# A change to a kernel

A Trainium2 kernel in raw Bass. Each change is traced through the code before it is run; then its result is given, and at the end why.

## The inputs

From the reference program:

~~~python
D_MODEL = 2048
BATCH = 1
SEQ = 256
DEPTH = 1
N_MEM = 256
D_MIX = 2 * D_MODEL
D_SSD = D_MIX // 2
D_SC = D_MIX - D_SSD
SSD_HEADDIM = 64
SSD_HEADS = D_SSD // SSD_HEADDIM
SSD_GROUPS = 4
SSD_STATE = 128
SSD_CONV = 4
SSD_CHUNK = 256
D_XBC = D_SSD + 2 * SSD_GROUPS * SSD_STATE
DT_MIN = 1e-3
DT_MAX = 1e-1
SC_CONV = 3
SC_GROUPS = 16
XA_HEADS = 4
XA_HEADDIM = 128
D_XA = XA_HEADS * XA_HEADDIM
D_FF = ((8 * D_MODEL + 3 * 256 - 1) // (3 * 256)) * 256
NORM_EPS = 1e-5
D_IN_PROJ = D_SSD + D_XBC + SSD_HEADS + 3 * D_SC
IN_SPLITS = [D_SSD,
             D_SSD + D_XBC,
             D_SSD + D_XBC + SSD_HEADS,
             D_SSD + D_XBC + SSD_HEADS + D_SC,
             D_SSD + D_XBC + SSD_HEADS + 2 * D_SC]
D_MIX_2 = D_MODEL
D_POOL = D_MIX_2 // 4
D_HYENA = 3 * D_MIX_2 // 8
D_GMLP = D_MIX_2 - D_POOL - D_HYENA
POOL_WINDOWS = (2, 4, 8, 16)
N_POOL_GROUPS = len(POOL_WINDOWS)
POOL_GROUP_DIM = D_POOL // N_POOL_GROUPS
HYENA_GROUP_DIM = 128
CHUNK = 128
def setup_inputs(seed=0):
    out = dict(first_inputs(seed))
    for name, value in second_inputs(seed + 1).items():
        if name != "x":
            out[name + "_2"] = value
    return out
def setup_inputs(seed=0):
    import zlib
    import numpy as np
    out = dict(_drawn_inputs(seed))
    spreads = {}
    factors = {'ssd_conv_b': 3.171,
     'd_skip': 6.956,
     'ssd_norm': 4.543,
     'sc_norm': 4.616,
     'mem_norm': 8.0,
     'norm_xa': 8.0,
     'norm_ffn': 4.46,
     'pool_b_2': 6.734,
     'hy_short_b_2': 8.0,
     'hy_filt_freq1_2': 8.0,
     'hy_filt_freq2_2': 23.059,
     'gm_ln_g_2': 3.082,
     'gm_ln_b_2': 8.0,
     'ffn_conv_b_2': 5.179,
     'norm_ffn_2': 3.046}
    for name, (base, spread) in spreads.items():
        noise = np.random.default_rng([zlib.crc32(name.encode()), seed]).standard_normal(out[name].shape)
        drawn = base * np.exp(spread * noise) if base else spread * noise
        out[name] = __import__('jax').numpy.asarray(drawn.astype(out[name].dtype))
    for name, factor in factors.items():
        out[name] = (out[name] * factor).astype(out[name].dtype)
    return out
~~~

## The kernel

This version passes the check below. Parts that the changes do not touch are left out, as marked.

~~~python
import concourse.bass as bass
from concourse import mybir
F32 = mybir.dt.float32
F32R = mybir.dt.float32r
ALU = mybir.AluOpType
ACT = mybir.ActivationFunctionType
AX = mybir.AxisListType
D = 2048
FT = 44
UN = 1024
NRAW = 4
NW = 4
# ... lines 13 to 24 left out
for _n, _c in PARAMS:
# ... lines 26 to 30 left out
for _n, _c in [("X1", 8192), ("XG", 8192), ("wh", NW * UN), ("wl", NW * UN), ("A", 13824), ("raw", NRAW * UN), ("hT", 4096),
               ("T", 13 * 256), ("R", 6 * 264), ("RS", 512), ("par", NPAR), ("ident", 128), ("ones", 128), ("gg", 16)]:
# ... lines 33 to 37 left out
        self.n, self.kind, self.i, self.src, self.c = n, kind, i, src, c
        self.groups, self.X, self.w, self.kn, self.ph = groups, X, w, kn, ph
        self.pair = (n + (ph > 2)) % 2 if pair is None else pair
        self.before = self.behind = None
# ... lines 42 to 44 left out
    def wait_ge(self, sem, n):
        if self.passed.get(id(sem), 0) < n:
            self.e.wait_ge(sem, n)
            self.passed[id(sem)] = n
EVAC = ("k", "u", "c", "b", "bc", "xs", "z", "q", "gate", "up", "hv", "hx1", "hx0", "pool", "gu")
CONV = {"c": 3, "bc": 4, "xs": 4, "hv": 3, "hx1": 3, "hx0": 3, "gate2": 3, "up2": 3}
PATTERN = {2: "CCCCCSCC", 3: "SCSCSCSC"}
# ... lines 52 to 57 stand in the diff
        col = Col(len(cols), kind, i, src, c, list(groups), X, w, kn, ph, pair)
        col.before = ([None] + [d for d in cols if d.pair == col.pair])[-1]
        cols.append(col)
        if run:
            units.extend((col, g) for g in col.groups)
        return col
    side = [add("u", 0, "w_sc", 0, range(4), "1", 0, run=False), add("c", 0, "w_sc", 16, range(4), "1", 0, run=False),
            add("b", 0, "w_sc", 8, range(4), "1", 0, pair=2, run=False)]
    units.extend((col, g) for g in range(4) for col in side)
# ... lines 67 to 95 left out
    units.extend((col, 0) for col in wo[0:4])
    for g in range(4):
        units.extend((col, g) for col in side)
# ... lines 99 to 101 left out
    def group(q, ph):
        col = add("G", q, "w_gu", q - 2, (), "1", ph, w=512, pair=4, run=False)
        pattern = PATTERN.get(q, "SCSCSCSC")
        summed = iter(range(pattern.count("S")))
        plain = iter(range(pattern.count("S"), 8))
        for kind in pattern:
# ... lines 108 to 114 left out
    def ffn1(ph, wg, wu, wd, after):
# ... lines 116 to 118 left out
        for q in range(2, 2 + NG):
            col = group(q, ph)
# ... lines 121 to 128 left out
    def sums(c, chunk, ph, high=False):
        return add("t", c, "w_downp", c, [k // 2 for k in chunk[::2]], "F0", ph, w=512, kn=2, pair=c % 2 + 2 * high)
    def ffn2(ph, wg, wu, wd, after):
        done = 0
        for p in range(FT // 2):
            add("gate", 22 + p, wg, p, range(4), "1", ph)
# ... lines 135 to 146 stand in the diff
            add(kind, c, "w_in_2", base + c, range(4), "1", 3)
        if kind == "gv":
            add("gv", 0, "w_gv0", 0, range(8), "1", 3, w=512, kn=2)
            add("gv", 1, "w_gv1", 0, range(4), "1", 3)
# ... lines 151 to 155 left out
    for col in cols:
        mine = [u for u, (c, g) in enumerate(units) if c is col]
        col.first, col.last = mine[0], mine[-1]
    return cols, units
COLS, UNITS = columns()
# ... lines 161 to 167 stand in the diff
        n = len(what)
        if part(u) == "b":
            q = len(nth) // 4
            what += [(c.src, c.c, 2 * g[1]), (c.src, c.c, 2 * g[1] + 1)]
            assert n % NRAW < NRAW - 1
            slot.update({u: n + 1, u + 1: n, u + 2: n, u + 3: n})
# ... lines 174 to 185 stand in the diff
        return [("P2", (j, 0), 1), ("P4", (j, 1), 1), ("P3", (j, 0), 0), ("P8", (j, 1), 0)]
    return {"b": [("P3", ("S", 3), 0), ("P2", (2 * j + 1, 0), 1)],
            "a": [("P1", (2 * j, 0), 0)],
            "c": [("P5", ("S", 0), 0), ("P7", ("S", 2), 1)],
# ... lines 190 to 198 stand in the diff
def convs(col):
    return CONV.get(col.kind + "2" if col.kind in ("gate", "up") and col.ph == 4 else col.kind, 0)
def tables():
    ev = cv = rt = rd = 0
    EV, CV, RT, RD, prev = {}, {}, {}, {}, {}
    last = {}
    taken = {}
    for c in COLS:
        if c.kind in EVAC:
# ... lines 208 to 210 left out
        if c.kind == "r":
            rt += 2
# ... lines 213 to 219 stand in the diff
                          ("S", c.kind in ("c", "b", "bc", "xs", "gate", "up", "hx1", "pool", "gu") or (c.kind == "rn" and c.i))):
            if has:
                prev[what, c.n] = last.get((what, c.n % 2))
                last[what, c.n % 2] = c
        if c.kind in ("r", "rn"):
# ... lines 225 to 228 left out
EVN, CVN, RTN, RDN, PREV = tables()
U_OSC = [[c for c in COLS if c.src == "w_osc"][7].last, [c for c in COLS if c.src == "w_osc"][-1].last]
U_OSSD = [c for c in COLS if c.src == "w_ossd"][-1].last
U_X1 = [max(c.last for c in COLS if c.X == "1" and c.ph == ph) for ph in range(5)]
U_O = [c for c in COLS if c.src == "w_o"][-1].last
U_V = of("v")[0].last
# ... lines 235 to 245 stand in the diff
    def put(s, piece, i):
        at.setdefault(s, []).append((piece, i))
# ... lines 248 to 265 left out
    for c in GROUPS:
# ... lines 267 to 274 left out
        put(U_SUM[c.i] + 2, "gsum1", c)
        put(e + 1, "gsum2", c)
        put(e + 2, "gsum3", c)
        put(e + 2, "gsilu1", c)
# ... lines 279 to 284 stand in the diff
        put(step, "nsq", (0, p))
# ... lines 286 to 295 left out
    for st in range(2):
# ... lines 297 to 305 left out
    for c in COLS:
        e = c.last
        es = max(e + 1, {"u": 13, "c": 13, "b": 14, "hv": U_DOWN[0][-1].last + 8}.get(c.kind, 0))
        if c.kind in ("gate", "up"):
            es = max(es, U_O + 7 if c.ph == 2 else U_OUT2 + 7)
        if c.kind in EVAC:
# ... lines 312 to 332 left out
        if c.kind in ("bc", "xs"):
# ... lines 334 to 371 left out
        if c.kind == "rn":
# ... lines 373 to 379 left out
            if c.i == 7:
# ... lines 381 to 385 left out
                root(e + 4, ni, (0, 1, 1, 3 if ni == 4 else 2))
# ... lines 387 to 395 stand in the diff
                    put(e + 6, "nfin2b", 0)
                    put(e + 6, "nbc2", 0)
                    put(e + 7, "ntr2", 0)
# ... lines 399 to 405 stand in the diff
            if c.groups[0] == 16:
                put(e + 1, "hb", c)
# ... lines 408 to 418 stand in the diff
            s = of("q")[0].last
# ... lines 420 to 429 left out
        if c.kind == "up":
            if convs(c):
                put(es + 1, "conv", c)
            late = 3 if c.i == FT - 1 else 0
            if late:
                put(es + 3, "conv2", c)
            d = 1 + (c.ph == 4 or c.i > 0) + late
# ... lines 437 to 442 stand in the diff
            put(s + 6, "fw3", 0)
# ... lines 444 to 458 left out
        if c.kind in ("hv", "hx1", "hx0"):
# ... lines 460 to 510 left out
OTHER = {"nmm", "nmm2", "ntr", "ntr2", "snt", "bmm", "dt5", "cbm", "ssd0", "ssd3", "sn0", "fz1m", "fz2m", "fhm", "fkm", "ztm", "zfm", "zim",
         "gmm", "pool1", "att0", "att3", "htr", "gtr", "hb"}
# ... lines 513 to 519 stand in the diff
        if broken.get(a, set()) - {"bmm", "fhm"}:
            order += [TWOS if q == 0 else HEAD if q % 4 == 1 else EVEN for q in range(b - a)]
# ... lines 522 to 531 left out
def program(nc, T_):
# ... lines 533 to 544 left out
    XG = at("XG", 8192, F32R)
    Gf = at("Gf", 8192, F32, base="XG")
    raw = at("raw", NRAW * UN)
    wh = at("wh", NW * UN, F32R)
# ... lines 549 to 556 left out
    A = at("A", 13824)
    XM = at("XM", 13824, F32R, base="A")
    pguards = [nc.psum_tensor(f"ps{i}", [128, 512], F32) for i in range(8)]
    banks = [g.__enter__() for g in pguards]
# ... lines 561 to 565 left out
    hi, lo, mm, mm0, hbP = sem("hi"), sem("lo"), sem("mm"), sem("mm0"), sem("hbP")
    evA, evD, evS, cvA, cvV = (sem(n) for n in ("evA", "evD", "evS", "cvA", "cvV"))
    rA, rD, rP = sem("rA"), sem("rD"), sem("rP")
    mh, ml, x1h, x1l = sem("mh"), sem("ml"), sem("x1h"), sem("x1l")
    bsh, bsl, yh, yl, oh, ol, ph, pl, poh, pol, hoh, hol, guh, gul = (sem(n) for n in (
        "bsh", "bsl", "yh", "yl", "oh", "ol", "ph", "pl", "poh", "pol", "hoh", "hol", "guh", "gul"))
    sq, acc, fold, nmm, nsq, nv = (sem(n) for n in ("sq", "acc", "fold", "nmm", "nsq", "nv"))
    sq2, acc2, fold2, nmm2, fA, fv, hA, hP = (sem(n) for n in ("sq2", "acc2", "fold2", "nmm2", "fA", "fv", "hA", "hP"))
# ... lines 574 to 582 left out
    qk, sm, dv, ex, pt, ptc, pv = (sem(n) for n in ("qk", "sm", "dv", "ex", "pt", "ptc", "pv"))
    gs, pr = sem("gs"), sem("pr")
    fP, fV, fl, fsA, fsV = sem("fP"), sem("fV"), sem("fl"), sem("fsA"), sem("fsV")
    zm, zP, zA, zfP, zfA, zfV, zkV, zkG, ziP, ziV, hoV = (sem(n) for n in (
        "zm", "zP", "zA", "zfP", "zfA", "zfV", "zkV", "zkG", "ziP", "ziV", "hoV"))
# ... lines 588 to 595 stand in the diff
        return GD + sum(10 if U_SUM[d.i] else 2 for d in GROUPS[:c.i - 2])
    def P(name, i=0, p=128):
        return par[0:p, POFF[name] + i:POFF[name] + i + 1]
    def a_(off, n, p=128):
        return A[0:p, off:off + n]
    def tile(i, n=1):
        return Tt[:, 256 * i:256 * (i + n)]
    def EVb(c, i=0, n=1):
        return tile(2 * (c.n % 2) + i, n)
    def Sb(c, i=0, n=1):
        return tile(4 + 2 * (c.n % 2) + i, n)
# ... lines 607 to 609 left out
    def hp(q, st):
        return hT[:, 1024 * q + 512 * st:1024 * q + 512 * st + 512]
    def ocol(a, st, n=1):
        return vT[:, 160 + a + st:160 + a + st + n]
    gfin = lambda q: a_(4096 + 512 * q, 512)
    def bank(c, i):
        return banks[2 * c.pair + i]
# ... lines 617 to 630 left out
    Ts = Rt[:, 528:1056].rearrange("p (k n) -> p k n", k=2)[:, :, 3:259]
# ... lines 632 to 644 stand in the diff
        r, what = SLOT[u] % NRAW, part(u)
        if what == "c":
            return Tc
        if what == "d":
# ... lines 649 to 705 left out
    def kt_in(kt):
        return kt if kt < 8 else kt - 36
    def pl_in(kt):
        if kt < 8:
            return kt
        return 2 * (kt // 4) + kt % 4 // 2 + 4 if kt < FT else kt - FT + 8 + 2 * NG
# ... lines 712 to 775 left out
        return banks[4 if ni in (2, 4, 5) else 6]
# ... lines 777 to 791 left out
    def sync(e):
        w = Waits(e)
        def load(n):
            src, a, b = LOADS[n]
# ... lines 796 to 805 left out
        col, g = UNITS[0]
# ... lines 807 to 859 left out
        for st, waits, a, b in ((0, ((outA, 2),), 0, 2), (0, ((outV, 2),), 2, 4), (1, ((outV, 3),), 2, 3), (1, ((outA, 3),), 0, 1),
                                (1, ((outV, 4),), 3, 4)):
# ... lines 862 to 868 left out
    def tensor(e):
# ... lines 870 to 873 left out
        def group(u):
            c, (what, j) = UNITS[u]
            w.wait_ge(lo, halves(u))
# ... lines 877 to 884 stand in the diff
                    elif c.i == 2:
                        w.wait_ge(evD, EVN[GROUPS[0].n - (1 if key in ("P3", "P8") else 2)])
                    elif c.i == 3:
                        if key in ("P2", "P3", "P4", "P8"):
                            w.wait_ge(rD, RDN[GROUPS[0].n + (1 if key in ("P2", "P3") else 2)])
                        else:
                            w.wait_ge(pl, 10)
                    elif key in ("P2", "P3", "P4", "P8"):
                        w.wait_ge(gD, gD0(c) - (2 if U_SUM[c.i - 1] else 0))
                        w.wait_ge(pl, 8 + 2 * (c.i - 2))
                    else:
# ... lines 896 to 903 stand in the diff
                W1, W2 = (ring[:, o + 512 * half:o + 512 * half + 512] for ring in (wh, wl))
                e.matmul(b, xh, W1, start=u == first, stop=False)
                e.matmul(b, xh, W2, start=False, stop=False)
                t = e.matmul(b, xl, W1, start=False, stop=u == last)
# ... lines 908 to 918 stand in the diff
            if u == c.first and c.src == "w_o" and c.i in (1, 2):
                w.wait_ge(ol, 2 * c.i)
            elif u == c.first and c.before:
                p = c.before
                if p.kind == "v":
                    w.wait_ge(vc, 2 * p.i + 2)
                elif p.kind == "gv":
# ... lines 926 to 936 stand in the diff
                w.wait_ge(lo, halves(u))
            st, sp = u == c.first, u == c.last
            if c.src == "w_gv1":
                for kk in range(c.kn):
# ... lines 941 to 943 left out
                    b0 = (u % NW) * UN + kk * c.w
                    W1, W2 = wh[:, b0:b0 + 256], wl[:, b0:b0 + 256]
                    for i in range(2):
                        xh, xl = x[:, i * 128:i * 128 + 128], x[:, 256 + i * 128:384 + i * 128]
                        e.matmul(bank(c, i)[:, 0:256], xh, W1, start=st and kk == 0, stop=False)
# ... lines 949 to 965 stand in the diff
                    t.then_inc(mm0, 1)
            elif c.src == "w_o":
                for kk in [k for k in tiles if k < 4]:
                    X, kx, s, n = xtile(c, kk)
                    w.wait_ge(s, n)
                    xh, xl = X[:, kx * 512:kx * 512 + 256], X[:, kx * 512 + 256:kx * 512 + 512]
                    for i in range(2):
                        b0 = (u % NW) * UN + kk * 256 + 128 * i
# ... lines 974 to 976 left out
            else:
                order = ONE if c.w == 128 else ORDER[u]
                for kk, i, low in order:
# ... lines 980 to 983 left out
                    b0 = (u % NW) * UN + kk * c.w + 128 * i
# ... lines 985 to 999 left out
        def turn(dst, src, n=128, p=128):
            return e.transpose(dst, src, ident[0:p, 0:p])
        for s in STEPS:
# ... lines 1003 to 1020 left out
            for piece, i in PLAN[s]:
# ... lines 1022 to 1074 left out
                if piece == "htr":
# ... lines 1076 to 1078 left out
                    w.wait_ge(rD, RDN[RN[5][7].n])
                    if i > 1:
                        w.wait_ge(htA, 2 * i - 2)
                    for st in range(2):
# ... lines 1083 to 1089 stand in the diff
                    w.wait_ge(bsqV, j + 1)
                    if j > 1:
# ... lines 1092 to 1244 left out
    def scalar(e):
        w = Waits(e)
        def copy(out, in_, scale=1.0):
            return e.activation(out, in_, ACT.Copy, scale=scale)
# ... lines 1249 to 1254 left out
        for s in STEPS:
            for piece, i in PLAN[s]:
# ... lines 1257 to 1345 left out
                if piece == "nrs2":
                    w.wait_ge(nmm2, 2)
                    w.wait_ge(evS, EVN[[c for c in COLS if c.src == "w_up"][-1].n])
                    copy(rsb(3), banks[5][:, 256:512]).then_inc(fA, 1)
                if piece == "hscale":
                    w.wait_ge(x1l, 16 * 3 + i + 1)
                    w.wait_ge(sq, 8 * 4)
                    w.wait_ge(sq2, 16)
                    copy(hk(i), hk(i), P("norm_final", i)).then_inc(hA, 1)
                if piece == "hev":
                    q, st = i
# ... lines 1357 to 1383 stand in the diff
                        for q in range(2):
                            w.wait_ge(og, 2 * q + st + 1)
                            w.wait_ge(nv, 35 + 5 * st)
                            copy(a_(2048 * st + 512 * q, 512), hp(q, st), ocol(14, st)).then_inc(outA, 1)
                    w.wait_ge(outA, 4)
                    e.dma_start(T_["out"][:, 2560:3072], a_(2560, 512)).then_inc(d_out[2], 16)
                if piece == "vcopy":
                    w.wait_ge(*((mm, U_V + 1) if i else (mm0, 1)))
                    w.wait_ge(nv, 10)
                    copy(vv(i), bank(VC, i)[:, :], col_of(1, 4 + i, 1)).then_inc(vc, 1)
                if piece in ("ev", "res"):
                    w.wait_ge(mm, i.last + 1)
# ... lines 1396 to 1528 left out
                if piece == "gsilu":
                    for n in range(2):
                        if convs(i):
                            w.wait_ge(cvV, CVN[i.n] - 1 + n)
                        else:
                            w.wait_ge(evS, EVN[i.n] - 1 + n)
                        e.activation(Sb(i, n), Sb(i, n), ACT.Silu).then_inc(gs, 1)
                if piece == "sb0":
# ... lines 1537 to 1539 left out
                    if i:
                        w.wait_ge(sbV, SBV + 5 * i - 1)
                    for n in range(2):
                        w.wait_ge(x1l, 16 * 2 + 2 * i + n + 1)
                        copy(Rt[:, 264 * n + 3:264 * n + 259], hk(2 * i + n), P("norm_ffn", 2 * i + n)).then_inc(sbA, 1)
# ... lines 1545 to 1550 stand in the diff
                    if i.i == 2:
                        w.wait_ge(pl, 8)
                        w.wait_ge(nrs, 4)
                    copy(gU, gbank(i, "P1")[:, :]).then_inc(gE, 1)
                if piece == "gsilu1":
                    for h, buf in enumerate((gU, gW)):
                        if not U_SUM[i.i]:
                            w.wait_ge(mm, i.last + 1)
                            w.wait_ge(gT, GT + 2 * (i.i - 2))
                            w.wait_ge(pl, 8)
                            w.wait_ge(nrs, 4)
                            src = gbank(i, ("P2", "P4")[h])[:, :]
                        else:
                            w.wait_ge(gD, gD0(i) + 5 + h)
                            src = buf
# ... lines 1566 to 1572 left out
                if piece == "prodh":
                    for n in range(2):
                        kt = 2 * i.i + n
# ... lines 1576 to 1595 left out
                if piece == "fsplit":
                    w.wait_ge(fP, 8)
                    for q in range(2):
                        w.wait_ge(fV, 24 + 2 * i + q)
                        src = (dec[:, 768 * i:768 * i + 768], hf[:, 1536 * i:1536 * i + 768])[q]
# ... lines 1601 to 1643 left out
    def vector(e):
        w = Waits(e)
        def tt(out, a, b, op):
            return e.tensor_tensor(out, a, b, op)
        def ts(out, a, s1, s2, op0, op1=None):
            return e.tensor_scalar(out, a, s1, s2, op0, op1) if op1 is not None else e.tensor_scalar(out, a, s1, s2, op0)
        def stt(out, a, s1, b, op0, op1):
            return e.scalar_tensor_tensor(out, a, s1, b, op0, op1)
        for s in STEPS:
            for piece, i in PLAN[s]:
# ... lines 1654 to 1673 left out
                if piece == "td":
# ... lines 1675 to 1679 left out
                    w.wait_ge(tS, TS + 3 * q + 2)
                    tt(Td[:, 512:1024], raw[:, r + 512:r + 1024], Td[:, 0:512], ALU.subtract).then_inc(tS, 1)
                if piece == "sb1":
                    A11, A21, A12, A22 = (blk(n) for n in range(4))
                    S1, S2, S3, S4 = (blk(4 + n) for n in range(4))
                    w.wait_ge(sbA, SBA + 3 * i + 2)
                    w.wait_ge(sbV, SBV + 5 * i)
                    stt(S1, A21, -1.0, A22, ALU.mult, ALU.subtract).then_inc(sbV, 1)
                    tt(S3, A11, A21, ALU.subtract).then_inc(sbV, 1)
                    w.wait_ge(sbV, SBV + 5 * i + 1)
                    stt(S2, S1, -1.0, A11, ALU.mult, ALU.subtract).then_inc(sbV, 1)
                    w.wait_ge(sbV, SBV + 5 * i + 3)
                    tt(S4, A12, S2, ALU.subtract).then_inc(sbV, 1)
# ... lines 1693 to 1698 stand in the diff
                    tt(gV_, gU, gbank(i, "P6")[:, :], ALU.add).then_inc(gD, 1)
                    w.wait_ge(gD, d + 1)
                    tt(gW, gV_, gbank(i, "P7")[:, :], ALU.add).then_inc(gD, 1)
                if piece == "gsum1":
                    d = gD0(i)
                    w.wait_ge(gD, d + 2)
                    tt(gX, gW, gbank(i, "P5")[:, :], ALU.add).then_inc(gD, 1)
                    tt(gV_, gV_, gbank(i, "P5")[:, :], ALU.add).then_inc(gD, 1)
                if piece in ("gsum2", "gsum3"):
                    d = gD0(i)
                    w.wait_ge(mm, i.last + 1)
                    w.wait_ge(gD, d + 4)
# ... lines 1711 to 2019 left out
                if piece == "prod":
                    c = i
                    gate = COLS[c.n - 1]
                    for n in range(2):
                        kt = 2 * c.i + n
# ... lines 2025 to 2030 left out
                if piece == "prodl":
                    c = i
                    for n in range(2):
                        kt = 2 * c.i + n
# ... lines 2035 to 2078 left out
                if piece == "fsplit":
                    for q in range(2):
                        w.wait_ge(fsA, 4 + 2 * i + q)
                        w.wait_ge(fV, 24 + 2 * i + q)
                        src = (dec[:, 768 * i:768 * i + 768], hf[:, 1536 * i:1536 * i + 768])[q]
# ... lines 2084 to 2226 left out
                if piece == "tsum":
                    w.wait_ge(mm, i.last + 1)
                    first = not i.groups[0]
# ... lines 2230 to 2247 left out
                if piece == "ores":
                    c = i
                    w.wait_ge(mm, c.last + 1)
                    for st in range(2):
                        p = [d for d in U_DOWN[1] if d.c == c.c and d.n < c.n]
                        if p:
                            w.wait_ge(rD, RDN[p[-1].n] - 1 + st)
                        else:
                            w.wait_ge(htA, 2 * c.c + st + 1)
                        tt(hp(c.c, st), hp(c.c, st), bank(c, st)[:, :], ALU.add).then_inc(rD, 1)
# ... lines 2258 to 2265 stand in the diff
                    tt(ocol(8, 0, 2), ocol(0, 0, 2), ocol(2, 0, 2), ALU.add).then_inc(fv, 1)
                    w.wait_ge(fv, 9)
                    tt(ocol(8, 0, 2), ocol(8, 0, 2), ocol(4, 0, 2), ALU.add).then_inc(fv, 1)
                    w.wait_ge(fv, 10)
                    ts(ocol(8, 0, 2), ocol(8, 0, 2), MEAN, EPS[6], ALU.mult, ALU.add).then_inc(fv, 1)
# ... lines 2271 to 2276 stand in the diff
                        w.wait_ge(nv, t0 + 1)
# ... lines 2278 to 2281 left out
                        stt(u, y, v, y, ALU.mult, ALU.mult).then_inc(nv, 1)
                        w.wait_ge(nv, t0 + 4)
                        stt(y, u, 1.5, y, ALU.add, ALU.mult).then_inc(nv, 1)
# ... lines 2285 to 2291 stand in the diff
        e.memset(Rt[:, :], 0.0).then_inc(s_ones, 1)
        def add(out, a, b, op=ALU.add):
            return e.tensor_tensor(out, a, b, op)
        for s in STEPS:
            for piece, i in PLAN[s]:
                if piece == "nsq" and 0 < i[1] < 7:
# ... lines 2298 to 2300 left out
                    w.wait_ge(sq, 8 * no(ni) + p + 1)
# ... lines 2302 to 2306 left out
                if piece == "nsq2" and 0 < i < 7:
                    a0 = tile(10, 2)
                    w.wait_ge(sq2, 2 * i + 2)
                    w.wait_ge(acc2, i - 1)
                    add(a0, a0, EVb(RN[4][i], 0, 2)).then_inc(acc2, 1)
                    if i == 6:
                        w.wait_ge(acc2, 6)
                        add(a0[:, 0:256], a0[:, 0:256], a0[:, 256:512]).then_inc(acc2, 1)
                if piece == "hscale":
# ... lines 2316 to 2321 stand in the diff
                        w.wait_ge(cvV, CVN[p.n])
                    else:
                        w.wait_ge(s_ones, 2)
                    for n in range(2):
                        w.wait_ge(evS, EVN[i.n] - 1 + n)
                        add(Rb(i, n)[:, 3:259], Sb(i, n), Uo[n], ALU.mult).then_inc(cG, 1)
                if piece == "bmul":
                    for n in range(2):
                        w.wait_ge(evS, EVN[i.n] - 1 + n)
                        w.wait_ge(cvV, CVN[COLS[i.n - 1].n] - 1 + n)
                        if i.i:
                            w.wait_ge(bsl, 2 * i.i)
                        add(Vo[n], Sb(i, n), Co[n], ALU.mult).then_inc(bG, 1)
# ... lines 2335 to 2375 left out
def kernel(**inputs):
# ... lines 2377 to 2381 left out
    I = {k: np.asarray(v) for k, v in inputs.items()}
# ... lines 2383 to 2395 left out
    arr = {}
    arr["w_zx"] = pack(w_in[:, 0:5120])
    wd = np.zeros((2048, 128), f)
# ... lines 2399 to 2407 left out
        arr[n] = pack(I[n][0])
    for n in ("w_gate", "w_up"):
        arr[n] = pack(I[n][0][:, 0:1024])
    gu = np.stack([I[n][0][:, 1024:5632].reshape(16, 128, 9, 512) for n in ("w_up", "w_gate")], axis=3)
    arr["w_gu"] = np.ascontiguousarray(gu.transpose(2, 0, 1, 3, 4)).reshape(9, 16, 128, 1024)
    arr["w_in_2"] = pack(I["w_in_2"][0][:, 0:3584])
    arr["w_gv0"] = pack(I["w_in_2"][0][:, 3584:4096], 512, 2)
    arr["w_gv1"] = pack(I["w_in_2"][0][:, 4096:4352])
    arr["w_out_2"] = pack(I["w_out_2"][0])
# ... lines 2417 to 2422 stand in the diff
    arr["xT"] = fm(I["x"][0])
    arr["memT"] = fm(I["mem"][0])
    v = I["mem"][0]
    arr["mtok"] = np.ascontiguousarray(v.reshape(2, 128, 2048).transpose(1, 0, 2)).reshape(128, 4096)
# ... lines 2427 to 2457 left out
    tt = np.linspace(0.0, 1.0, 256, dtype=f)[:, None]
# ... lines 2459 to 2464 left out
    arr["f_w2"] = np.tile(arr["f_w2"], (1, 2))
# ... lines 2466 to 2477 left out
~~~

## The check

Each version is built for the chip and then run in the instruction-level simulator with its race detector on. The run must end, and the outputs must be finite and agree with the reference within bounds. A version can fail by a data race, a semaphore race, a deadlock, NaN or inf, wrong values, a read of memory that it has not written, or a refusal by the build. The simulator fills memory that was never written with NaN and refuses most reads of bytes that still belong to an earlier tile.

## Change 1, to the kernel above

~~~diff
--- before.py
+++ after.py
@@ -52,6 +52,8 @@
 NG = 9
 NS = 4
 SUMS_AT = (5, 8, 11, 18)
+DOWN = ["SCSC"] * 4 + ["CCSCSC"]
+SEVEN = [(1,2,)] * 4 + [(1,2,)]
 def columns():
     cols, units = [], []
     def add(kind, i, src, c, groups, X, ph, w=256, kn=4, pair=None, run=True):
@@ -135,12 +137,24 @@
             add("up", 22 + p, wu, p, range(4), "1", ph)
             while done < 4 and chunks[done][-1] < 2 * p:
                 turned("o", chunks[done], wd, ph)
+                seven(done, ph)
                 done += 1
         turned("o", chunks[4], wd, ph)
+        seven(4, ph)
         turned("on", chunks[5], wd, after)
     def turned(kind, chunk, wd, ph):
-        for c in range(4):
-            add(kind, c, wd, c, [k // 2 for k in chunk[::2]], "F1", ph, w=512, kn=2, pair=c if c > 1 else None)
+        for c in (2, 3):
+            add(kind, c, wd, c, [k // 2 for k in chunk[::2]], "F1", ph, w=512, kn=2, pair=2 if kind == "o" and c == 2 else 3 if kind == "o" and chunk[0] < 32 else None)
+    def seven(q, ph):
+        col = add("D", q, "w_downg", 0, (), "F1", ph, w=512, pair=5, run=False)
+        summed, plain = iter(SEVEN[q]), iter([p for p in range(len(DOWN[q])) if p not in SEVEN[q]])
+        for kind in DOWN[q]:
+            if kind == "S":
+                p = 4 * q + next(summed)
+                units.extend((col, (part, p)) for part in "bacd")
+            else:
+                p = 4 * q + next(plain)
+                units.extend((col, ("C", k)) for k in (2 * p, 2 * p + 1))
     ffn1(2, "w_gate", "w_up", "w_down", 3)
     for kind, base, n in (("hv", 8, 3), ("hx1", 5, 3), ("gv", 14, 0), ("hx0", 2, 3), ("pool", 0, 2), ("gu", 11, 3)):
         for c in range(n):
@@ -161,7 +175,7 @@
 NU = len(UNITS)
 def part(u):
     c, g = UNITS[u]
-    return g[0] if c.kind == "G" else None
+    return g[0] if c.kind in "GD" else None
 def loads():
     what, slot, free, nth = [], {}, [], {}
     for u, (c, g) in enumerate(UNITS):
@@ -174,12 +188,13 @@
             nth.update({v: q for v in range(u, u + 4)})
             free += [(u + 1, 3 * q + 1), (u + 1, 3 * q + 3)]
         elif part(u) in (None, "C"):
-            what.append((c.src, c.c, g[1] if c.kind == "G" else g - 9 if c.src == "w_down" else g))
+            what.append((c.src, c.c, g[1] if c.kind in "GD" else g - 9 if c.src == "w_down" else g))
             slot[u] = n
             free.append((u, 0))
     return what, slot, free, nth
 LOADS, SLOT, FREE, NTH = loads()
 GROUPS = [c for c in COLS if c.kind == "G"]
+SEVENS = [c for c in COLS if c.kind == "D"]
 def jobs(u):
     c, (what, j) = UNITS[u]
     if what == "C":
@@ -190,9 +205,9 @@
             "d": [("P6", ("S", 1), 0), ("P4", (2 * j + 1, 1), 1)]}[what]
 ENDS = {}
 for _u in range(NU):
-    if UNITS[_u][0].kind == "G":
+    if UNITS[_u][0].kind in "GD":
         for _key, _, _ in jobs(_u):
-            _c = UNITS[_u][0].i
+            _c = UNITS[_u][0].n
             ENDS[_c, _key] = (ENDS.get((_c, _key), (_u,))[0], _u)
 def of(kind):
     return [c for c in COLS if c.kind == kind]
@@ -213,7 +228,7 @@
             rd += 2
         if c.kind == "rn":
             rd += 2 if c.src == "w_o" else 4
-        if c.kind == "t" or c.kind in ("o", "on") and c.c < 2:
+        if c.kind in ("t", "o", "on"):
             rd += 2
         EV[c.n], CV[c.n], RT[c.n], RD[c.n] = ev, cv, rt, rd
         for what, has in (("EV", c.kind in EVAC or c.kind == "r" or (c.kind == "rn" and c.ph == 3)), ("R", convs(c)),
@@ -235,11 +250,15 @@
 U_O0 = [c for c in COLS if c.src == "w_o"][0].first
 U_DOWN = [[c for c in COLS if c.src in w] for w in (("w_downp", "w_down"), ("w_down_2",))]
 U_SUM = {c.i: max([u for u in range(c.first, c.last) if part(u) == "d"], default=None) for c in GROUPS}
+U_SEVEN = {c.i: max(u for u in range(c.first, c.last) if part(u) == "d") for c in SEVENS}
+SUMMED = sorted({UNITS[u][1][1] for u in range(NU) if part(u) == "b" and UNITS[u][0].kind == "D"})
 U_OUT2 = [c for c in COLS if c.src == "w_out_2"][-1].last
 SSD0 = {}
 def slot_reader(f, kt):
     if kt < 16:
         return U_O if f == 0 else U_OUT2
+    if f and kt - 16 < 8 * len(SEVENS):
+        return SEVENS[(kt - 16) // 8].last
     return [c for c in U_DOWN[f] if c.groups[0] * c.kn <= kt - 16 < (c.groups[-1] + 1) * c.kn][-1].last
 def schedule():
     at = {}
@@ -279,6 +298,16 @@
         put(e + 3, "gprod", c)
         put(e + 4, "gtr", c)
         put(e + 5, "gsplit", c)
+    for c in SEVENS:
+        put(U_SEVEN[c.i] + 1, "dsum0", c)
+        put(U_SEVEN[c.i] + 2, "dsum1", c)
+        put(c.last + 1, "dsum2", c)
+        put(c.last + 2, "dsum3", c)
+        put(c.last + 3, "dadd", c)
+        if c.i == 4:
+            for q in range(2):
+                put(c.last + 5, "osq", q)
+                put(c.last + 6, "ogain", q)
     for k, step in enumerate((0, 0, 1, 1, 3, 3, 4, 4, 5, 6, 6, 7)):
         put(step, "xgain", 4 + k)
     for p, step in enumerate((2, 2, 3, 4, 5, 5, 6, 7)):
@@ -387,9 +416,9 @@
                 if c.src == "w_out_2":
                     for q in range(4):
                         put(e + 14 + 8 * (q // 2), "htr", q)
-                    for q in range(2):
+                    for q in range(4):
                         for st in range(2):
-                            put(e + 15 + 2 * q + st, "hev", (q, st))
+                            put(e + 15 + 2 * (q % 2) + 8 * (q // 2) + st, "hev", (q, st))
                     put(e + 16, "gload", 0)
                 if c.ph == 3:
                     put(e + 5, "nfin2", 0)
@@ -399,7 +428,7 @@
                     put(e + 8, "nrs2", 0)
                     for k in range(16):
                         put(e + 8 + k // 2, "hscale", k)
-        if c.kind in ("o", "on") and c.c < 2:
+        if c.kind == "o" or c.kind == "on" and c.c < 3:
             put(e + 1, "ores", c)
         if c.kind == "t":
             put(e + 1, "tsum", c)
@@ -408,11 +437,11 @@
                 put(e + 2, "hadd", c)
         if c.kind == "on":
             if c.c < 3:
-                put(e + (2 if c.c < 2 else 1), "osq", c)
-                put(e + (3 if c.c < 2 else 2), "ogain", c)
+                put(e + 2, "osq", 2)
+                put(e + 3, "ogain", 2)
             if c.c == 2:
-                put(e + 2, "opre", 0)
-                put(e + 3, "opart", 0)
+                put(e + 3, "opre", 0)
+                put(e + 4, "opart", 0)
             if c.c == 3:
                 put(e + 1, "ofin", c)
         if c.kind == "v":
@@ -437,6 +466,9 @@
             put(es + d, "prod", c)
             put(es + d + 1, "prodh", c)
             put(es + d + 2, "prodl", c)
+            if c.ph == 4 and c.i - FT // 2 in SUMMED:
+                put(es + d + 1, "ds1", c)
+                put(es + d + 2, "ds2", c)
         if c.kind == "gate" and c.i == 0:
             s = U_O + 1
             put(s, "fload", 0)
@@ -513,7 +545,7 @@
 def unit_orders():
     broken = {s + 1: {piece for piece, i in PLAN[s]} & OTHER for s in STEPS if s >= 0}
     starts = sorted({0, *(s for s, other in broken.items() if other and s < NU),
-                     *(u for u in range(1, NU) if UNITS[u - 1][0].src in ("w_v", "w_o", "w_down_2", "w_downp", "w_gv1", "w_gu") and
+                     *(u for u in range(1, NU) if UNITS[u - 1][0].src in ("w_v", "w_o", "w_down_2", "w_downp", "w_gv1", "w_gu", "w_downg") and
                        UNITS[u][0].src != UNITS[u - 1][0].src)})
     order = []
     for a, b in zip(starts, starts[1:] + [NU]):
@@ -588,8 +620,8 @@
     vg_s, lnV, lnA, lnG, gP, gV, ug, um = (sem(n) for n in ("vg", "lnV", "lnA", "lnG", "gP", "gV", "ug", "um"))
     pV, pP, p2V = (sem(n) for n in ("pV", "pP", "p2V"))
     htP, htA, og, outA, outV = (sem(n) for n in ("htP", "htA", "og", "outA", "outV"))
-    tS, gE, gD, gT, sbA, sbV = ex, sm, dv, qk, pt, ptc
-    TS, GE, GD, GT, SBA, SBV = 8, 16, 16, 4, 4, 4
+    tS, gE, gD, gT, sbA, sbV, dG = ex, sm, dv, qk, pt, ptc, acc2
+    TS, GE, GD, GT, SBA, SBV, DG = 8, 16, 16, 4, 4, 4, 7
     def gE0(c):
         return GE + sum(3 if U_SUM[d.i] else 2 for d in GROUPS[:c.i - 2])
     def gD0(c):
@@ -632,13 +664,23 @@
     twos = lambda v: v.rearrange("p (k n) -> p k n", k=2)
     sums = [tile(0, 2)] + [a_(o, 512) for o in (9728, 10240, 10752, 11264, 11776, 12288, 12800)]
     Sx = lambda j: XM[:, 3584 + 1024 * j:4608 + 1024 * j]
+    dU, dV, dW, dX = (a_(11776 + 512 * i, 512) for i in range(4))
+    Sy = lambda p: [XM[:, o:o + 1024] for o in (9728, 10752, 6144)][SEVEN[min(p // 4, 4)].index(p - 4 * min(p // 4, 4))]
+    dblk = lambda n: tile(8, 2)[:, 128 * n:128 * n + 128]
     F2 = lambda k: XG[:, 512 * (k % 16):512 * (k % 16) + 1024].rearrange("p (k n) -> p k n", k=2)
     def gbank(c, key):
+        if c.kind == "D":
+            b = 2 * (c.n % 2)
+            return banks[{"P1": b, "P6": b + 1, "P5": 2 - b, "P7": 3 - b, "P2": 4, "P3": 5, "P4": 6, "P8": 7}[key]]
         if c.i == 2:
             gate, up = [d for d in COLS if d.kind in ("gate", "up") and d.ph == 2][-2:]
             return {"P2": bank(gate, 0), "P4": bank(gate, 1), "P3": bank(up, 0), "P8": bank(up, 1),
                     "P1": banks[4], "P6": banks[5], "P5": banks[6], "P7": banks[7]}[key]
         return banks[{"P1": 0, "P6": 1, "P5": 2, "P7": 3, "P2": 4, "P3": 5, "P4": 6, "P8": 7}[key]]
+    def dE0(c):
+        return GE + sum(3 if U_SUM[d.i] else 2 for d in GROUPS) + c.i
+    def dD0(c):
+        return gD0(GROUPS[-1]) + 10 + 8 * c.i
     def tbank(c, m):
         return banks[m if c.i == 2 else 4 + m]
     def source(u):
@@ -877,8 +919,17 @@
             o = (u % NW) * UN
             for key, (k, h), half in jobs(u):
                 b = gbank(c, key)[:, :]
-                first, last = ENDS[c.i, key]
-                if u == first:
+                first, last = ENDS[c.n, key]
+                if u == first and c.kind == "D":
+                    if key in ("P2", "P3", "P4", "P8"):
+                        w.wait_ge(rD, RDN[c.n - (2 if key in ("P2", "P3") or c.i == 4 else 1)])
+                        if c.i == 4:
+                            w.wait_ge(gD, dD0(c))
+                    else:
+                        w.wait_ge(evD, EVN[c.n - 3])
+                        if c.i == 4 and COLS[c.n - 1].pair == (c.n + (key in ("P5", "P7"))) % 2:
+                            w.wait_ge(rD, RDN[c.n - 1])
+                elif u == first:
                     if c.i == 2 and key in ("P1", "P6", "P5", "P7"):
                         w.wait_ge(fV, 35)
                         w.wait_ge(fl, 6)
@@ -896,8 +947,13 @@
                         pair = 0 if key in ("P1", "P6") else 1
                         w.wait_ge(rD, RDN[[d for d in COLS if d.kind in ("r", "t") and d.n < c.n and d.pair == pair][-1].n])
                 if k == "S":
-                    w.wait_ge(sbV, SBV + 5 * j + 5)
-                    xh, xl = (Sx(j)[:, p + 128 * h:p + 128 * h + 128] for p in (0, 512))
+                    m = NS + SUMMED.index(j) if c.kind == "D" else j
+                    w.wait_ge(sbV, SBV + 5 * m + 5)
+                    S = Sy(j) if c.kind == "D" else Sx(j)
+                    xh, xl = (S[:, p + 128 * h:p + 128 * h + 128] for p in (0, 512))
+                elif c.kind == "D":
+                    w.wait_ge(pl, pl_in(FT + k) + 1)
+                    xh, xl = (XG[:, 512 * (k % 16) + p + 128 * h:512 * (k % 16) + p + 128 * h + 128] for p in (0, 256))
                 else:
                     w.wait_ge(x1l, 16 * c.ph + k + 1)
                     xh, xl = (X1[:, 512 * k + p + 128 * h:512 * k + p + 128 * h + 128] for p in (0, 256))
@@ -908,11 +964,15 @@
             t.then_inc(mm, 1)
         def unit(u, tiles=range(8), halves_=(0, 1)):
             c, g = UNITS[u]
-            if c.kind == "G":
+            if c.kind in "GD":
                 return group(u)
             if u == c.first and c.behind and U_SUM[c.behind.i]:
                 w.wait_ge(gE, gE0(c.behind) + 1)
                 w.wait_ge(gD, gD0(c.behind) + (4 if c.pair % 2 else 1))
+            if u == c.first and c.n > 1 and c.n < len(COLS) and "D" in (COLS[c.n - 1].kind, COLS[c.n - 2].kind):
+                d = [d for d in SEVENS if d.n < c.n][-1]
+                w.wait_ge(gE, dE0(d) + 1)
+                w.wait_ge(gD, dD0(d) + (1 if c.n == d.n + 1 else 4))
             if u == c.first and c.kind == "t" and c.pair > 1:
                 w.wait_ge(fV, 35)
                 w.wait_ge(fl, 6)
@@ -926,11 +986,8 @@
                     w.wait_ge(vg_s, 2 * p.i + 2)
                 elif p.kind == "dt":
                     w.wait_ge(dtV, 1)
-                elif p.kind in ("r", "rn", "t"):
+                elif p.kind in ("r", "rn", "t", "o", "on"):
                     w.wait_ge(rD, RDN[p.n])
-                elif p.kind in ("o", "on"):
-                    if p.c < 2:
-                        w.wait_ge(rD, RDN[p.n])
                 else:
                     w.wait_ge(evD, EVN[p.n])
             if u > 1:
@@ -949,17 +1006,22 @@
                         e.matmul(bank(c, i)[:, 0:256], xh, W2, start=False, stop=False)
                         t = e.matmul(bank(c, i)[:, 0:256], xl, W1, start=False, stop=sp and kk == c.kn - 1)
             elif c.w == 512:
-                goes = c.kind in ("o", "on") and c.c > 1
+                if u == c.first and c.pair > 1 and c.kind in ("o", "on"):
+                    d = [d for d in SEVENS if d.n < c.n]
+                    if d:
+                        w.wait_ge(gD, dD0(d[-1]) + 8)
+                    else:
+                        w.wait_ge(htA, 8)
                 for kk in range(c.kn):
                     X, kx, s, n = xtile(c, g * c.kn + kk)
                     w.wait_ge(s, n)
                     b0 = (u % NW) * UN + kk * 512
                     for i in halves_:
                         xh, xl = (X[:, kx * 512 + o + 128 * i:kx * 512 + o + 128 * i + 128] for o in (0, 256))
-                        e.matmul(bank(c, i)[:, :], xh, wh[:, b0:b0 + 512], start=not goes and st and kk == 0, stop=False)
+                        e.matmul(bank(c, i)[:, :], xh, wh[:, b0:b0 + 512], start=st and kk == 0, stop=False)
                         e.matmul(bank(c, i)[:, :], xh, wl[:, b0:b0 + 512], start=False, stop=False)
                         t = e.matmul(bank(c, i)[:, :], xl, wh[:, b0:b0 + 512], start=False,
-                                     stop=sp and kk == c.kn - 1 and (not goes or c.kind == "on"))
+                                     stop=sp and kk == c.kn - 1)
                 if u == NU - 1 and halves_[-1] == 0:
                     t.then_inc(mm0, 1)
                 if u == U_V and halves_[-1] == 0:
@@ -1083,7 +1145,7 @@
                         b = banks[4 + 2 * (i % 2) + st]
                         for n in range(4):
                             t = e.matmul(b[:, 128 * n:128 * n + 128], hk(4 * i + n)[:, 128 * st:128 * st + 128], ident[:, :],
-                                         start=n == 0, stop=i < 2 and n == 3, is_transpose=True)
+                                         start=n == 0, stop=n == 3, is_transpose=True)
                     t.then_inc(htP, 1)
                 if piece == "bmm":
                     j = i.i
@@ -1357,27 +1419,25 @@
                     w.wait_ge(htP, q + 1)
                     w.wait_ge(x1l, 16 * 4 + 4 * q + 4)
                     w.wait_ge(sq, 8 * 4 + 2 * q + 2)
-                    copy(hp(q, st), banks[4 + 2 * q + st][:, :]).then_inc(htA, 1)
+                    copy(hp(q, st), banks[4 + 2 * (q % 2) + st][:, :]).then_inc(htA, 1)
                 if piece == "osq":
                     for st in range(2):
-                        if i.c < 2:
-                            w.wait_ge(rD, RDN[i.n] - 1 + st)
-                            src = hp(i.c, st)
+                        if i < 2:
+                            w.wait_ge(dG, DG + 4 * (len(SEVENS) - 1) + 2 * i + st + 1)
                         else:
-                            w.wait_ge(mm, i.last + 1)
-                            src = bank(i, st)[:, :]
-                        if i.c:
-                            w.wait_ge(sq, 39 + 2 * i.c + st)
-                        e.activation(tile(8 + 2 * st, 2), src, ACT.Square, accum_out=ocol(2 * i.c, st)).then_inc(sq, 1)
+                            w.wait_ge(rD, RDN[COLS[-2].n] - 1 + st)
+                        if i:
+                            w.wait_ge(sq, 39 + 2 * i + st)
+                        e.activation(tile(8 + 2 * st, 2), hp(i, st), ACT.Square, accum_out=ocol(2 * i, st)).then_inc(sq, 1)
                 if piece == "opre":
                     w.wait_ge(s_ones, 1)
                     w.wait_ge(nv, 30)
                     e.activation(vT[:, 8:9], ones[:, 0:1], ACT.Sqrt)
                 if piece == "ofin":
                     for st in range(2):
-                        w.wait_ge(*((mm, NU) if st else (mm0, 2)))
+                        w.wait_ge(rD, RDN[i.n] - 1 + st)
                         w.wait_ge(sq, 45 + st)
-                        e.activation(tile(8 + 2 * st, 2), bank(i, st)[:, :], ACT.Square, accum_out=ocol(6, st)).then_inc(sq, 1)
+                        e.activation(tile(8 + 2 * st, 2), hp(3, st), ACT.Square, accum_out=ocol(6, st)).then_inc(sq, 1)
                         w.wait_ge(sq, 47 + st)
                         w.wait_ge(fv, 11)
                         e.activation(ocol(12, st), ocol(6, st), ACT.Sqrt, bias=ocol(8, st), scale=MEAN).then_inc(nsq, 1)
@@ -1545,6 +1605,15 @@
                 if piece == "sb2":
                     w.wait_ge(sbV, SBV + 5 * i + 4)
                     copy(twos(Sx(i)[:, 0:512]), Ts).then_inc(sbA, 1)
+                if piece == "ds2":
+                    m = NS + SUMMED.index(i.i - FT // 2)
+                    w.wait_ge(sbV, SBV + 5 * m + 4)
+                    copy(Sy(i.i - FT // 2)[:, 0:512], tile(8, 2)).then_inc(sbA, 1)
+                if piece == "dsum0":
+                    w.wait_ge(mm, U_SEVEN[i.i] + 1)
+                    if i.i:
+                        w.wait_ge(dG, DG + 4 * i.i)
+                    copy(dU, gbank(i, "P1")[:, :]).then_inc(gE, 1)
                 if piece == "gsum0":
                     w.wait_ge(mm, U_SUM[i.i] + 1)
                     w.wait_ge(gT, GT + 2 * (i.i - 2))
@@ -1693,6 +1762,40 @@
                 if piece == "sb2":
                     w.wait_ge(sbA, SBA + 3 * i + 3)
                     tt(twos(Sx(i)[:, 512:1024]), Ts, twos(Sx(i)[:, 0:512].bitcast(F32)), ALU.subtract).then_inc(sbV, 1)
+                if piece == "ds1":
+                    m = NS + SUMMED.index(i.i - FT // 2)
+                    A11, A21, A12, A22 = (Sb(i, n)[:, 128 * h:128 * h + 128] for n in range(2) for h in range(2))
+                    S1, S2, S3, S4 = (dblk(n) for n in range(4))
+                    w.wait_ge(pr, kt_in(2 * i.i + 1) + 1)
+                    w.wait_ge(sbA, SBA + 3 * NS + m - NS)
+                    w.wait_ge(sbV, SBV + 5 * m)
+                    stt(S1, A21, -1.0, A22, ALU.mult, ALU.subtract).then_inc(sbV, 1)
+                    tt(S3, A11, A21, ALU.subtract).then_inc(sbV, 1)
+                    w.wait_ge(sbV, SBV + 5 * m + 1)
+                    stt(S2, S1, -1.0, A11, ALU.mult, ALU.subtract).then_inc(sbV, 1)
+                    w.wait_ge(sbV, SBV + 5 * m + 3)
+                    tt(S4, A12, S2, ALU.subtract).then_inc(sbV, 1)
+                if piece == "ds2":
+                    m = NS + SUMMED.index(i.i - FT // 2)
+                    w.wait_ge(sbA, SBA + 3 * NS + m - NS + 1)
+                    tt(Sy(i.i - FT // 2)[:, 512:1024], tile(8, 2), Sy(i.i - FT // 2)[:, 0:512].bitcast(F32), ALU.subtract).then_inc(sbV, 1)
+                if piece == "dsum0":
+                    d = dD0(i)
+                    w.wait_ge(gE, dE0(i) + 1)
+                    tt(dV, dU, gbank(i, "P6")[:, :], ALU.add).then_inc(gD, 1)
+                    w.wait_ge(gD, d + 1)
+                    tt(dW, dV, gbank(i, "P7")[:, :], ALU.add).then_inc(gD, 1)
+                if piece == "dsum1":
+                    d = dD0(i)
+                    w.wait_ge(gD, d + 2)
+                    tt(dX, dW, gbank(i, "P5")[:, :], ALU.add).then_inc(gD, 1)
+                    tt(dV, dV, gbank(i, "P5")[:, :], ALU.add).then_inc(gD, 1)
+                if piece in ("dsum2", "dsum3"):
+                    d = dD0(i)
+                    w.wait_ge(mm, i.last + 1)
+                    w.wait_ge(gD, d + 4)
+                    for buf, key in ((dU, "P2"), (dW, "P4")) if piece == "dsum2" else ((dV, "P3"), (dX, "P8")):
+                        tt(buf, buf, gbank(i, key)[:, :], ALU.add).then_inc(gD, 1)
                 if piece == "gsum0":
                     d = gD0(i)
                     w.wait_ge(gE, gE0(i) + 1)
@@ -2258,8 +2361,8 @@
                 if piece == "ogain":
                     w.wait_ge(d_b2, 96)
                     for st in range(2):
-                        w.wait_ge(sq, 41 + 2 * i.c + st)
-                        tt(hp(i.c, st), hp(i.c, st) if i.c < 2 else bank(i, st)[:, :], gfin(i.c), ALU.mult).then_inc(og, 1)
+                        w.wait_ge(sq, 41 + 2 * i + st)
+                        tt(hp(i, st), hp(i, st), gfin(i), ALU.mult).then_inc(og, 1)
                 if piece == "opart":
                     w.wait_ge(sq, 46)
                     w.wait_ge(fv, 8)
@@ -2271,6 +2374,9 @@
                 if piece == "ofin":
                     for st in range(2):
                         v, u, y, t0 = ocol(10, st), ocol(12, st), ocol(14, st), 30 + 5 * st
+                        w.wait_ge(*((mm, NU) if st else (mm0, 2)))
+                        w.wait_ge(rD, RDN[[d for d in U_DOWN[1] if d.c == 3 and d.n < i.n][-1].n])
+                        tt(hp(3, st), hp(3, st), bank(i, st)[:, :], ALU.add).then_inc(rD, 1)
                         w.wait_ge(sq, 47 + st)
                         w.wait_ge(fv, 11)
                         stt(v, ocol(6, st), MEAN, ocol(8, st), ALU.mult, ALU.add).then_inc(nv, 1)
@@ -2285,7 +2391,7 @@
                         w.wait_ge(nv, t0 + 5)
                         w.wait_ge(og, 5 + st)
                         ts(a_(2048 * st + 1024, 512), hp(2, st), y, None, ALU.mult).then_inc(outV, 1)
-                        stt(a_(2048 * st + 1536, 512), bank(i, st)[:, :], y, gfin(3), ALU.mult, ALU.mult).then_inc(outV, 1)
+                        stt(a_(2048 * st + 1536, 512), hp(3, st), y, gfin(3), ALU.mult, ALU.mult).then_inc(outV, 1)
     def gpsimd(e):
         w = Waits(e)
         e.memset(ones[:, :], 1.0).then_inc(s_ones, 1)
@@ -2316,6 +2422,13 @@
                     w.wait_ge(hA, i + 1)
                     w.wait_ge(nrs, 5)
                     add(hk(i), hk(i), rsb(4), ALU.mult).then_inc(hP, 1)
+                if piece == "dadd":
+                    w.wait_ge(htA, 4)
+                    for n, buf, q, st in ((5, dU, 0, 0), (6, dW, 0, 1), (7, dV, 1, 0), (8, dX, 1, 1)):
+                        w.wait_ge(gD, dD0(i) + n)
+                        if i.i:
+                            w.wait_ge(dG, DG + 4 * i.i)
+                        add(hp(q, st), hp(q, st), buf).then_inc(dG, 1)
                 if piece == "cmul":
                     p = PREV["R", i.n]
                     if p:
@@ -2417,6 +2530,8 @@
     arr["w_gate_2"] = pack(I["ffn_w_up_2"][0][:, 0:5632])
     arr["w_val_2"] = pack(I["ffn_w_up_2"][0][:, 5632:])
     arr["w_down_2"] = pack(I["ffn_w_down_2"][0], 512, 2)
+    dg = I["ffn_w_down_2"][0][:, 0:1024].reshape(44, 128, 2, 512)
+    arr["w_downg"] = np.ascontiguousarray(dg[:, :, ::-1]).reshape(1, 44, 128, 1024)
     arr["gfin"] = np.ascontiguousarray(I["norm_final_2"]).reshape(1, 2048)
     def fm(x):
         return np.ascontiguousarray(x.T.reshape(-1, 128, 256).transpose(1, 0, 2)).reshape(128, -1)
~~~

### Trace

1. Hunks in order.
- `DOWN`, `SEVEN`: patterns for five new columns of kind "D".
- `turned` keeps c = 2, 3 (pairs 2 and 3, otherwise default). `seven` adds D columns reading `w_downg`.
- `part`, `loads`, `ENDS`, `SEVENS`: D treated like G, with `ENDS` keyed by `.n`.
- `tables`: rD += 2 for every t, o, on.
- `U_SEVEN`, `SUMMED`, `slot_reader`: last S unit, summed pairs, last reader of an XG slot.
- `schedule`: dsum0..3, dadd, ds1, ds2, moved osq/ogain, four hev, opre/opart one step later.
- Names: dG = acc2, DG = 7; dU..dX at A 11776..13823; Sy in XM; dblk in tile(8,2); D banks.
- Tensor: start waits for D, for columns after D, and for pairs 2 and 3; no accumulation onto transposes.
- Scalar, vector, gpsimd: hev, osq, ofin, ds, dsum, dadd. Host: `w_downg`.

2. Coverage of K. For q < 4, "SCSC" with SEVEN (1,2) gives S p=4q+1, C 4q, S 4q+2, C 4q+3. For q = 4, "CCSCSC" has plain positions [0,3,4,5]: C16, C19, S17, C20, S18, C21. All 22 pairs occur once. `SUMMED` has 10 entries, 1, 2, 5, 6, 9, 10, 13, 14, 17, 18. Closed.

3. Does the algebra land in the right outputs? ds1 takes A11, A21, A12, A22 as (k0,st0), (k0,st1), (k1,st0), (k1,st1). Then S1 = -(A21+A22), S3 = A11-A21, S2 = A21+A22-A11, S4 = A12-S2, the same formulas as sb1. The sums are U = P1+P2, W = P1+P6+P7+P4, V = P1+P6+P5+P3, X = P1+P6+P7+P5+P8. Plain jobs put P2 and P4 on half 1 and P3 and P8 on half 0. `dg[:, :, ::-1]` makes half 1 columns 0:512, so dU and dW belong to q = 0 and dV and dX to q = 1. dadd uses exactly that. Closed.

4. Raw ring assertion `n % NRAW < NRAW - 1`. An S adds two loads and a C pair two. In D0 the S loads are at n and n+4; in D4 at n+4 and n+8. The residue therefore stays that of the D start, and gate/up columns add 4 loads each. The residue before phase 4 rests partly on omitted columns.

5. Counters. sb pieces give sbA 3 and sbV 5 each for m < 4. ds gives sbA 1 and sbV 4+1, matching `SBA + 3 * NS + m - NS` and `SBV + 5 * m`. gE rises by one per D, matching `dE0`. gD rises 2+2+2+2 = 8, matching `dD0`. acc2 before use: nsq2 for i = 1..6 gives 6, plus the fold, is 7 = DG. dadd adds 4 per D. Closed.

6. Sy reuse. D0 reads Sy(1) and Sy(2); p = 5 rewrites the first. Is ds2 ordered after D0 with no mm wait of its own? With eight-k chunks D0 is issued after up p=4 and before gate p=5. ds1(5) waits on pr, whose product derives from an evacuation that waited for up 5. The Trainium skill's TensorE page states that MATMULs start and complete in program order, so D0 is complete. D3 against p = 17 is the same: chunk 3 is turned after p = 16. Closed, given that chunk size.

7. Scratch tile(8,2). ds1(m) waits for sbA of the previous hi copy and sbV of the previous lo subtraction. ds1 reads `Sb`, and prodl on the same queue comes one step later. The final osq writes tile(8,2) after dG, which follows gD, which follows ds2 on vector. Whether an omitted conv piece uses tile 8 cannot be seen. Within ds1 the waits +1 and +3 guard S1→S2 and S2→S4, as same-engine dependencies need.

8. XG slots. For kt - 16 = 0..27 `slot_reader` returns `SEVENS[(kt - 16) // 8].last`, later than the o columns of that chunk. D waits `pl_in(FT + k) + 1`, that is k + 27, before reading. Closed.

9. PSUM banks, D0..D3. P2, P3 are banks 4, 5, last held by o c=2 = COLS[n-2]. P4, P8 are 6, 7, held by o c=3 = COLS[n-1]. The waits name those. P1..P7 use banks 0 to 3, last held by gate and up (n-4, n-3); `evD, EVN[c.n - 3]` covers both. Next o columns wait `dD0 + 8`; the first ones wait htA 8, all hev copies.
D4: o c=3 has pair (n-1+1)%2 = n%2, which is P1/P6's pair; the condition selects those keys and waits for its rD. Banks 6, 7 were last D3's, covered by `gD >= dD0(c)`.
After a D, column n+1 has pair n%2 (P1, P6): gE+1 and gD+1 cover the copy and the P6 add. Column n+2 has P5/P7: gD+4 covers both P5 adds. Closed.

10. dU..dX reuse. The scalar copy into dU for i waits dG ≥ 7+4i, all adds of i-1. Vector writes dV, dW only after gE from that copy, and dX later still. dadd waits 5, 6, 7, 8, matching U, W, V, X. Each dadd waits for the previous one's dG before reading hp again. The end 11776+2048 = 13824 equals A's size.

11. hev and htr. q = 2 waits htA 2 and q = 3 waits htA 4 before rewriting banks 4..7. ores without predecessor waits 2c+st+1, the count of hev(c, st). Closed.

12. End of the kernel: is there an order cycle? With L units in an `on` column and D4 ending at E, osq 0 and 1 stand at E+5, osq 2 at E+L+2, opart at E+L+4 and ofin at E+2L+1. For L ≥ 3 the queue order is osq 0, 1, 2 and opart before ofin (ties keep put order). For L = 2, osq 2 would wait sq 43 ahead of its producers. L comes from `chunks[5]`, which is left out. The offsets +5 and +6 fit L = 4 (E+5, E+6, then E+6, E+7, opart E+8, ofin E+9), but no printed line fixes it. This stays open.

13. ofin counts. sq is 40 before osq, 44 after q = 0 and 1, 46 after q = 2, then 47 and 48. RD counts c = 3, and ofin increments rD once per st, so scalar's `RDN[i.n] - 1 + st` matches. Vector's st=0 tail needs only scalar's st=0 results, so no cycle. It reads bank st=0 at mm0 2 while PE writes the other bank. og reaches 4, then 5 and 6 as waited.

14. Weighing. Algebra, counters, banks and buffer reuse agree. The riskiest new accesses are the D-bank handovers, closed by `dD0(d) + (1 if c.n == d.n + 1 else 4)`. What remains is the hidden length of the last chunk, where a short one would deadlock the tail, and hidden users of tile 8 and A above 9728. The printed lines give no definite fault, so a pass is the forecast.

Verdict before the run: it passes the check (chance of passing: 77 in 100).

### Result

The version passed the check. It also gave the right result on a Trainium2 chip.

## Why change 1 passed

A near version failed with a data race:

~~~text
PsumBankConflict: PSUM bank conflict (core 0): Activation READ(ps2) and the earlier PE WRITE(ps2) both use PSUM bank 2, partitions 0-31, and nothing orders them: the earlier instruction is PE instruction #10545 and engine Activation is only synchronized with PE instructions through #10536.
Prior Instruction I-13877 :  PE Matmult out=[dt.float32@ps2_set:[[512, 128], [1, 512]]] in=[dt.float32r@wh_54_set+3072:[[4096, 128], [1, 512]], dt.float32r@XG_51_set+3328:[[8192, 128], [1, 128]]] start_tensor_calc=False stop_tensor_calc=True tile_size=(128, 128) tile_position=(0, 0)  update:S[mm]++1
[cut]
~~~

From that version to this one:

~~~diff
--- before.py
+++ after.py
@@ -53,6 +53,6 @@
 NS = 4
 SUMS_AT = (5, 8, 11, 18)
-DOWN = ["SCSS"] * 4 + ["CCSCSC"]
-SEVEN = [(1,2,3,)] * 4 + [(1,2,)]
+DOWN = ["SCSC"] * 4 + ["CCSCSC"]
+SEVEN = [(1,2,)] * 4 + [(1,2,)]
 def columns():
     cols, units = [], []
@@ -670,11 +670,11 @@
     F2 = lambda k: XG[:, 512 * (k % 16):512 * (k % 16) + 1024].rearrange("p (k n) -> p k n", k=2)
     def gbank(c, key):
+        if c.kind == "D":
+            b = 2 * (c.n % 2)
+            return banks[{"P1": b, "P6": b + 1, "P5": 2 - b, "P7": 3 - b, "P2": 4, "P3": 5, "P4": 6, "P8": 7}[key]]
         if c.i == 2:
             gate, up = [d for d in COLS if d.kind in ("gate", "up") and d.ph == 2][-2:]
             return {"P2": bank(gate, 0), "P4": bank(gate, 1), "P3": bank(up, 0), "P8": bank(up, 1),
                     "P1": banks[4], "P6": banks[5], "P5": banks[6], "P7": banks[7]}[key]
-        if c.kind == "D":
-            b = 2 * (c.n % 2)
-            return banks[{"P1": b, "P6": b + 1, "P5": 2 - b, "P7": 3 - b, "P2": 4, "P3": 5, "P4": 6, "P8": 7}[key]]
         return banks[{"P1": 0, "P6": 1, "P5": 2, "P7": 3, "P2": 4, "P3": 5, "P4": 6, "P8": 7}[key]]
     def dE0(c):
~~~

The easiest place to break is `dsum0`, which reads P1 before the D column ends. It waits `w.wait_ge(mm, U_SEVEN[i.i] + 1)`, and `U_SEVEN` searches `range(c.first, c.last)`, which leaves out `c.last`. That covers P1 only if the last summed pair is not the end of the column. `DOWN = ["SCSC"] * 4 + ["CCSCSC"]` ensures this: every column ends in a C pair, whose jobs write only P2, P4, P3 and P8, so P1 is complete.

The near version had `"SCSS"` with `(1,2,3,)`. There the last `d` unit is `c.last` and is excluded, so `U_SEVEN` names the `d` of the second S. The third S writes P1 again in unit `a`. The message fits: Activation is synchronized through #10536, and the write is #10545, nine later. Unit `b` has two jobs and `a` one, three matmuls each: 6 + 3 = 9. The operand `XG` +3328 is 512*6 + 256, that is k % 16 = 6 and h = 0, which is `("P1", (2 * j, 0), 0)` for p = 3 or p = 11, with `stop` true. The near version's `gbank` tests `c.i == 2` first and so gives the D column of p = 11 bank 4 for P1. The column is therefore the first D, with P1 in bank 2, and the reader is the `dU` copy, whose wait ends at the `d` unit nine matmuls earlier.

The diff also moves the `c.kind == "D"` branch of `gbank` ahead of `c.i == 2`. That mends a second fault, the wrong banks for the third D column, which is not the one reported.

The deciding rule is the message's: accesses by two engines to one PSUM bank and the same partitions must be ordered. The Trainium skill's PSUM page gives the same rule per bank and quadrant.

The trace in hindsight. Steps 9 and 10 carried the forecast, with bank handovers and dU reuse. A gap remains: step 1 calls `U_SEVEN` "last S unit", and no step asks whether P1 is finished when `dsum0` reads it, which is where the near version broke. The passing pattern closes it. Step 9 also does not ask whether `c.i == 2` in `gbank` could catch the third D column; the printed order of the branches closes that. Step 12's doubt about the length of the last chunk is settled by the result: the tail does not deadlock. Steps 4, 6, 7 and 12 rested partly on left-out lines: the raw residue, the chunk sizes, users of tile 8, and `chunks[5]` with the tie order. The pass removes those doubts for this version.

To carry over. When a pattern decides which units write an accumulator that is read before its column ends, compare the last writing unit with the unit the reader waits for, and check whether a `range` bound drops the column's last unit.
